# A change to a kernel

A Trainium2 kernel in Tile. Each change is traced through the code before it is run; then its result is given, and at the end why.

## The inputs

From the reference program:

~~~python
D_MODEL = 2048
BATCH = 1
SEQ = 256
DEPTH = 2
N_MIXERS = 2
N_A = (DEPTH + 1) // 2
N_B = DEPTH // 2
CHUNK = 128
A_WIDTH = D_MODEL
A_GROUPS = 16
A_GROUP_DIM = A_WIDTH // A_GROUPS
B_HEADS = 16
B_HEAD_DIM = D_MODEL // B_HEADS
Q_BLOCK = 128
FFN_HIDDEN = ((-(-8 * D_MODEL // 3) + 255) // 256) * 256
N_MOD = 6
EPS = 1e-6
kernel_name = "hybrid_sgu_fox_adaln_trunk"
_drawn_inputs = setup_inputs
def setup_inputs(seed: int = 0) -> dict:
    key = jax.random.key(seed)
    ks = jax.random.split(key, 24)
    D, F_H, AW = D_MODEL, FFN_HIDDEN, A_WIDTH
    nrm = lambda k, shape, s: jax.random.normal(k, shape, jnp.float32) * s
    x = nrm(ks[0], (BATCH, SEQ, D), 1.0)
    c = nrm(ks[1], (BATCH, D), 1.0)
    ada_w = nrm(ks[2], (DEPTH, D, N_MOD * D), 0.5 * D ** -0.5)
    ada_b = nrm(ks[3], (DEPTH, N_MOD * D), 0.02)
    norm_mix_g = 1.0 + nrm(ks[4], (DEPTH, D), 0.02)
    norm_ffn_g = 1.0 + nrm(ks[5], (DEPTH, D), 0.02)
    a_w_in = nrm(ks[6], (N_A, D, 2 * AW), D ** -0.5)
    a_b_in = nrm(ks[7], (N_A, 2 * AW), 0.02)
    a_ln_g = 1.0 + nrm(ks[8], (N_A, AW), 0.02)
    a_ln_b = nrm(ks[9], (N_A, AW), 0.02)
    a_w_s = nrm(ks[10], (N_A, A_GROUPS, CHUNK, CHUNK), CHUNK ** -0.5)
    a_b_s = 1.0 + nrm(ks[11], (N_A, A_GROUPS, CHUNK), 0.02)
    a_w_out = nrm(ks[12], (N_A, AW, D), AW ** -0.5)
    b_w_qkv = nrm(ks[13], (N_B, D, 3 * D), D ** -0.5)
    b_w_f = nrm(ks[14], (N_B, D, B_HEADS), 0.5 * D ** -0.5)
    b_w_in = jnp.concatenate([b_w_qkv, b_w_f], axis=-1)
    b_b_f = jax.random.uniform(ks[15], (N_B, B_HEADS), jnp.float32, 1.0, 6.0)
    b_w_out = nrm(ks[16], (N_B, D, D), D ** -0.5)
    ffn_w_gate = nrm(ks[17], (DEPTH, D, F_H), D ** -0.5)
    ffn_w_up = nrm(ks[18], (DEPTH, D, F_H), D ** -0.5)
    ffn_w_down = nrm(ks[19], (DEPTH, F_H, D), F_H ** -0.5)
    final_g = 1.0 + nrm(ks[20], (D,), 0.02)
    return {"x": x, "c": c, "ada_w": ada_w, "ada_b": ada_b,
            "norm_mix_g": norm_mix_g, "norm_ffn_g": norm_ffn_g,
            "a_w_in": a_w_in, "a_b_in": a_b_in, "a_ln_g": a_ln_g, "a_ln_b": a_ln_b,
            "a_w_s": a_w_s, "a_b_s": a_b_s, "a_w_out": a_w_out,
            "b_w_in": b_w_in, "b_b_f": b_b_f, "b_w_out": b_w_out,
            "ffn_w_gate": ffn_w_gate, "ffn_w_up": ffn_w_up, "ffn_w_down": ffn_w_down,
            "final_g": final_g}
def setup_inputs(seed=0):
    import zlib
    import numpy as np
    out = dict(_drawn_inputs(seed))
    spreads = {}
    factors = {'norm_mix_g': 8.0,
     'norm_ffn_g': 6.686,
     'a_b_in': 8.0,
     'a_ln_g': 8.0,
     'a_ln_b': 8.0,
     'a_b_s': 8.0,
     'final_g': 2.874}
    for name, (base, spread) in spreads.items():
        noise = np.random.default_rng([zlib.crc32(name.encode()), seed]).standard_normal(out[name].shape)
        drawn = base * np.exp(spread * noise) if base else spread * noise
        out[name] = __import__('jax').numpy.asarray(drawn.astype(out[name].dtype))
    for name, factor in factors.items():
        out[name] = (out[name] * factor).astype(out[name].dtype)
    return out
~~~

## The kernel

This version passes the check below.

~~~python
from contextlib import ExitStack
import concourse.bass as bass
import concourse.tile as tile
from concourse import mybir
from concourse._compat import with_exitstack
from concourse.masks import make_identity
F32 = mybir.dt.float32
F32R = mybir.dt.float32r
AF = mybir.ActivationFunctionType
ALU = mybir.AluOpType
AX = mybir.AxisListType
PSUM = bass.MemoryType.PSUM
DRAM = bass.MemoryType.DRAM
P = 128
D = 2048
T = 256
KT = D // P
FH = 5632
FG = FH // 512
NB = T // P
HEADS = 16
EPS = 1e-6
NEG = -3.0e38
SCALE = 1.0 / float(128.0**0.5)
SH1, SC1, G1, SH2, SC2, G2 = range(6)
@with_exitstack
def trunk_kernel(
    ctx: ExitStack,
    tc: tile.TileContext,
    x,
    c,
    ada_w,
    ada_b,
    norm_mix_g,
    norm_ffn_g,
    a_w_in,
    a_b_in,
    a_ln_g,
    a_ln_b,
    a_w_s,
    a_b_s,
    a_w_out,
    b_w_in,
    b_b_f,
    b_w_out,
    ffn_w_gate,
    ffn_w_up,
    ffn_w_down,
    final_g,
    out,
):
    nc = tc.nc
    const = ctx.enter_context(tc.tile_pool(name="const", bufs=1))
    hpool = ctx.enter_context(tc.tile_pool(name="hpool", bufs=4))
    mgp = ctx.enter_context(tc.tile_pool(name="mgp", bufs=4))
    rawp = ctx.enter_context(tc.tile_pool(name="rawp", bufs=5))
    hlp = ctx.enter_context(tc.tile_pool(name="hlp", bufs=4))
    accp = ctx.enter_context(tc.tile_pool(name="accp", bufs=2))
    tmp = ctx.enter_context(tc.tile_pool(name="tmp", bufs=1))
    small = ctx.enter_context(tc.tile_pool(name="small", bufs=4))
    psm = ctx.enter_context(tc.tile_pool(name="psm", bufs=6, space=PSUM))
    psx = ctx.enter_context(tc.tile_pool(name="psx", bufs=2, space=PSUM))
    dram = ctx.enter_context(tc.tile_pool(name="dram", bufs=1, space=DRAM))
    def misc():
        return psx.tile([P, 512], F32, tag="misc", name="misc")
    rows = mgp.tile([P, 16, P], F32, tag="mg", name="rows")
    rows_a, rows_b, rows_c = rows[:96, 0, :], [rows[:96, 1 + i, :] for i in range(2)], rows[:32, 3, :]
    c_row = rows[:16, 4, :]
    def rows_of(v):
        return v.rearrange("o (b p) -> (o b) p", p=P)
    ident = const.tile([P, P], F32, name="ident")
    make_identity(nc, ident)
    nc.sync.dma_start(out=c_row, in_=rows_of(c))
    xt = [mgp.tile([P, D], F32, tag="mg", name="xt") for _ in range(NB)]
    for t in range(NB):
        nc.sync.dma_start(out=xt[t], in_=x[0, P * t : P * t + P, :])
    for r0, n, v in (
        (0, 32, norm_mix_g),
        (32, 32, norm_ffn_g),
        (64, 16, a_b_in[:, 0:D]),
        (80, 16, final_g.rearrange("(o d) -> o d", o=1)),
    ):
        nc.gpsimd.dma_start(out=rows_a[r0 : r0 + n, :], in_=rows_of(v))
    for i in range(2):
        nc.gpsimd.dma_start(out=rows_b[i], in_=rows_of(ada_b[i : i + 1]))
    for i, v in enumerate((a_ln_g, a_ln_b)):
        nc.gpsimd.dma_start(out=rows_c[16 * i : 16 * i + 16, :], in_=rows_of(v))
    bf_col = const.tile([HEADS, 1], F32, name="bf_col")
    nc.gpsimd.dma_start(out=bf_col, in_=b_b_f.rearrange("o h -> h o"))
    fold = const.tile([P, P], F32, name="fold")
    nc.vector.tensor_reduce(
        out=fold[:, :32], in_=ident.rearrange("p (a j) -> p j a", a=4), axis=AX.X, op=ALU.add
    )
    for a in range(1, 4):
        nc.vector.tensor_copy(out=fold[:, 32 * a : 32 * a + 32], in_=fold[:, :32])
    ones = const.tile([P, P], F32, name="ones")
    nc.vector.memset(ones, 1.0)
    eps_col = const.tile([P, 1], F32, name="eps_col")
    nc.vector.memset(eps_col, EPS)
    cact = const.tile([P, KT], F32, name="cact")
    nc.scalar.activation(out=cact[:, 0:1], in_=eps_col, func=AF.Silu)
    pt = misc()
    nc.tensor.transpose(out=pt[:, :16], in_=c_row, identity=ident[:16, :16])
    nc.scalar.activation(out=cact, in_=pt[:, :16], func=AF.Silu)
    cols = const.tile([P, 96], F32, name="cols")
    cols = const.tile([P, 96], F32, name="cols")
    ln_cols = const.tile([P, 32], F32, name="ln_cols")
    lng_col, lnb_col = ln_cols[:, 0:16], ln_cols[:, 16:32]
    gain_mix = [cols[:, 16 * i : 16 + 16 * i] for i in range(2)]
    gain_ffn = [cols[:, 32 + 16 * i : 48 + 16 * i] for i in range(2)]
    bu_col = cols[:, 64:80]
    fg_col = cols[:, 80:96]
    mod = [const.tile([P, 96], F32, name=f"mod{i}") for i in range(2)]
    acol = [[const.tile([P, KT], F32, name=f"acol{i}_{j}") for j in range(2)] for i in range(2)]
    def table(dst, src):
        n = src.shape[0]
        pt = banks(1)[0]
        nc.tensor.transpose(out=pt[:, :n], in_=src, identity=ident[:n, :n])
        nc.vector.tensor_copy(out=dst, in_=pt[:, :n])
    ada_v = [ada_w[i].rearrange("(kt p) (v n) -> p kt v n", p=P, n=D) for i in range(2)]
    ada_acc = {}
    in_bank = [True]
    lo_last, paced = [], []
    summing = []
    places = []
    def ada_chunk(layer, v, b0, q):
        raw = places.pop(0) if places else rawp.tile([P, 4, 512], F32, tag="raw", name="raw")
        nc.sync.dma_start(
            out=raw, in_=ada_v[layer][:, 4 * q : 4 * q + 4, v, P * b0 : P * b0 + 512]
        )
        if q == 0:
            ada_acc[0] = (
                misc() if in_bank[0] else accp.tile([P, 512], F32, tag="acc", name="acc"),
                in_bank[0],
            )
        acc, banked = ada_acc[0]
        for k in range(4):
            kt = 4 * q + k
            if (layer, v, b0) in on_pe:
                with ExitStack() as order:
                    if behind:
                        order.enter_context(tc.issue_after(behind[-1].ins))
                    nc.tensor.matmul(
                        acc[32 * k : 32 * k + 32, :], lhsT=cact32[:, kt, :], rhs=raw[:, k, :],
                        start=(q == 0), stop=(q == 3), skip_group_check=True,
                    )
                continue
            with ExitStack() as order:
                if paced:
                    order.enter_context(tc.issue_after(lo_last[-2].ins))
                if kt == 0:
                    nc.vector.tensor_scalar(
                        out=acc, in0=raw[:, k, :], scalar1=cact[:, 0:1], scalar2=None,
                        op0=ALU.mult,
                    )
                else:
                    nc.vector.scalar_tensor_tensor(
                        out=acc, in0=raw[:, k, :], scalar=cact[:, kt : kt + 1], in1=acc,
                        op0=ALU.mult, op1=ALU.add,
                    )
        if q == 3:
            ada_sum(layer, v, b0, acc, banked)
    def ada_sum(layer, v, b0, acc, banked):
        red = small.tile([P, 4], F32, tag="red", bufs=2, name="red")
        if (layer, v, b0) in on_pe:
            kept = accp.tile([P, 512], F32, tag="acc", name="kept")
            summing[:] = [nc.scalar.copy(out=kept, in_=acc)]
            pt = misc()
            for b in range(4):
                nc.tensor.matmul(
                    pt[:, b : b + 1], lhsT=kept[:, P * b : P * b + P], rhs=ones[:, 0:1],
                    start=True, stop=True,
                )
            nc.vector.tensor_add(
                out=mod[layer][:, 16 * v + b0 : 16 * v + b0 + 4],
                in0=pt[:, 0:4], in1=mod[layer][:, 16 * v + b0 : 16 * v + b0 + 4],
            )
            return ada_col(layer, v, b0)
        if banked:
            kept = accp.tile([P, 512], F32, tag="acc", name="kept")
            nc.scalar.copy(out=kept, in_=acc)
            acc = kept
        pt = misc()
        for b in range(4):
            bs = slice(P * b, P * b + P)
            nc.tensor.transpose(out=pt[:, bs], in_=acc[:, bs], identity=ident)
        for b in range(4):
            junk = tmp.tile([P, T], F32, tag="t", bufs=5, name="junk")
            nc.scalar.activation(
                out=junk[:, :P], in_=pt[:, P * b : P * b + P], func=AF.Identity,
                accum_out=red[:, b : b + 1],
            )
        dst = mod[layer][:, 16 * v + b0 : 16 * v + b0 + 4]
        nc.vector.tensor_add(out=dst, in0=dst, in1=red)
        ada_col(layer, v, b0)
    def ada_col(layer, v, b0):
        dst = mod[layer][:, 16 * v + b0 : 16 * v + b0 + 4]
        half, what = divmod(v, 3)
        if what == 1:
            s = slice(b0, b0 + 4)
            nc.vector.scalar_tensor_tensor(
                out=acol[layer][half][:, s], in0=dst, scalar=1.0,
                in1=(gain_mix, gain_ffn)[half][layer][:, s], op0=ALU.add, op1=ALU.mult,
            )
        ready.add((layer, v, b0))
    on_pe = {(0, v, b) for v in (SH1, SC1) for b in range(0, KT, 4)}
    cact32 = const.tile([P, KT, 32], F32, name="cact32")
    nc.vector.memset(cact32, 0.0)
    nc.vector.tensor_copy(out=cact32[:, :, 0:1], in_=cact.rearrange("p (k o) -> p k o", o=1))
    ready = set()
    ada_todo = [
        (layer, v, b0, q)
        for layer in range(2) for half in range(2)
        for v, b0 in [(3 * half + w, b) for b in range(0, KT, 4) for w in range(2)]
        + [(3 * half + 2, b) for b in range(0, KT, 4)]
        for q in range(4)
    ]
    pump_at = [0.0]
    def ada_next():
        if ada_todo:
            ada_chunk(*ada_todo.pop(0))
    def pump(n):
        pump_at[0] += n
        while pump_at[0] >= 1.0:
            pump_at[0] -= 1.0
            ada_next()
    behind = []
    def whole_sets():
        while ada_todo and ada_todo[0][3]:
            ada_next()
    def between(last, rest):
        if not ada_todo:
            return
        if not rest:
            on_pe.add(ada_todo[0][:3])
        behind[:] = [last]
        for _ in range(3 if rest else 1):
            ada_next()
        behind.clear()
    def need(layer, v, b0):
        while (layer, v, b0) not in ready:
            ada_next()
    n_split = [0, 2]
    def split(out_hi, out_lo, src, eng=None):
        nc.scalar.copy(out=out_hi, in_=src)
        n_split[0] += 1
        if eng is None:
            eng = nc.gpsimd if n_split[0] % n_split[1] == 0 else nc.vector
        ins = eng.tensor_sub(out=out_lo, in0=src, in1=out_hi.bitcast(F32))
        if eng is nc.vector:
            lo_last.append(ins)
    hold = []
    def wchunk(view, k0, nk, c0):
        raw = rawp.tile([P, 4, 512], F32, tag="raw", name="raw")
        nc.sync.dma_start(out=raw[:, :nk, :], in_=view[:, k0 : k0 + nk, c0 : c0 + 512])
        parts = []
        for a in range(0, nk, 2):
            n = min(2, nk - a)
            hi = hlp.tile([P, 2, 512], F32R, tag="hi", name="hi")
            lo = hlp.tile([P, 2, 512], F32R, tag="lo", name="lo")
            with ExitStack() as order:
                behind, eng = hold.pop(0) if hold else ((), None)
                for ins in behind:
                    order.enter_context(tc.issue_after(ins.ins))
                split(hi[:, :n, :], lo[:, :n, :], raw[:, a : a + n, :], eng)
            parts.append((k0 + a, n, hi, lo))
        return parts
    last_mm, ada_first = [], [True]
    def mm_a(ps, parts, xs, first, last, fused=True, order="p"):
        steps = [(k0 + k, hi[:, k, :], lo[:, k, :]) for k0, n, hi, lo in parts for k in range(n)]
        if order == "p":
            runs = [(j, steps[a : a + 2]) for a in range(0, len(steps), 2) for j in range(4)]
        elif order == "k":
            runs = [(j, [st]) for st in steps for j in range(4)]
        else:
            runs = [(j, steps) for j in range(4)]
        for j, some in runs:
            js = slice(P * j, P * j + P)
            for kt, hi, lo in some:
                x, o, start = xs(kt), ps[j][:, 0:T], kt == first
                if fused:
                    nc.tensor.matmul(ps[j], lhsT=hi[:, js], rhs=x, start=start, stop=False)
                else:
                    nc.tensor.matmul(o, lhsT=hi[:, js], rhs=x[:, 0:T], start=start, stop=False)
                    nc.tensor.matmul(o, lhsT=hi[:, js], rhs=x[:, T:], start=False, stop=False)
                last_mm[:] = [
                    nc.tensor.matmul(
                        o, lhsT=lo[:, js], rhs=x[:, 0:T], start=False, stop=(kt == last)
                    )
                ]
    def mm_b(ps, parts, xs, first, last, fused=True, order="p"):
        for k0, n, hi, lo in parts:
            for t in range(NB):
                for k in range(n):
                    kt = k0 + k
                    xh = xs(kt)[:, P * t : P * t + P]
                    xl = xs(kt)[:, T + P * t : T + P * t + P]
                    nc.tensor.matmul(ps[t], lhsT=xh, rhs=hi[:, k, :], start=(kt == first), stop=False)
                    nc.tensor.matmul(ps[t], lhsT=xh, rhs=lo[:, k, :], start=False, stop=False)
                    last_mm[:] = [
                        nc.tensor.matmul(
                            ps[t], lhsT=xl, rhs=hi[:, k, :], start=False, stop=(kt == last)
                        )
                    ]
    def banks(n):
        return [psm.tile([P, 512], F32, tag="mm", name="mm") for _ in range(n)]
    def proj(
        mm, nbank, view, c0, xs, k0=0, k1=KT, rate=0.0, fused=True, head=False, tail=False,
        prep=None, also=None,
    ):
        ps = banks(nbank)
        for k in range(k0, k1, 4):
            if prep and k > k0:
                prep(k)
            parts = wchunk(view, k, min(4, k1 - k), c0)
            order = "k" if head and k == k0 else "j" if tail and k + 4 >= k1 else "p"
            mm(ps, parts, xs, k0, k1 - 1, fused, order)
            if not tail:
                behind[:] = last_mm if ada_first else []
                pump(rate)
                behind.clear()
                ada_first.clear()
            if also:
                also((k - k0) // 4)
        return ps
    def summed(ps):
        s = tmp.tile([P, T], F32, tag="t", bufs=5, name="us")
        nc.scalar.copy(out=s, in_=ps[:, T:])
        nc.vector.tensor_add(out=s, in0=ps[:, 0:T], in1=s)
        return s
    xT = const.tile([P, KT, T], F32, name="xT")
    ssq = const.tile([P, T], F32, name="ssq")
    rstd = const.tile([P, T], F32, name="rstd")
    def add_square(kt):
        if kt == 0:
            return ssq, nc.scalar.activation(out=ssq, in_=xT[:, kt, :], func=AF.Square)
        sq = tmp.tile([P, T], F32, tag="t", bufs=5, name="sq")
        ins = nc.scalar.activation(out=sq, in_=xT[:, kt, :], func=AF.Square)
        if kt < KT - 1:
            nc.gpsimd.tensor_add(out=ssq, in0=ssq, in1=sq)
        return sq, ins
    def rsqrt(y, ms, n, width):
        parts = y.shape[0]
        h = tmp.tile([P, T], F32, tag="t", bufs=5, name="nwt0")[:parts, :width]
        t = tmp.tile([P, T], F32, tag="t", bufs=5, name="nwt1")[:parts, :width]
        first = nc.scalar.activation(
            out=y, in_=ms, func=AF.Abs_reciprocal_sqrt, bias=eps_col[:parts], scale=1.0 / n
        )
        nc.vector.tensor_scalar(
            out=h, in0=ms, scalar1=-0.5 / n, scalar2=-0.5 * EPS, op0=ALU.mult, op1=ALU.add
        )
        nc.vector.tensor_mul(out=t, in0=y, in1=y)
        nc.vector.tensor_mul(out=t, in0=t, in1=h)
        last = nc.vector.scalar_tensor_tensor(
            out=y, in0=t, scalar=1.5, in1=y, op0=ALU.add, op1=ALU.mult
        )
        return first, last
    def load_table(func, after):
        nc.scalar.activation(out=rstd[:, 0:1], in_=after, func=func)
    def norm(sq, stt, square):
        between(last_mm[0], False)
        pn = misc()
        nc.tensor.matmul(pn[:, :T], lhsT=ones, rhs=ssq, start=True, stop=False)
        done = nc.tensor.matmul(pn[:, :T], lhsT=ones, rhs=sq, start=False, stop=True)
        between(done, True)
        table, newton = rsqrt(rstd, pn[:, :T], D, T)
        return [((stt, square), nc.vector), ((newton, table), nc.vector)]
    def head_start(first, prep):
        made = prep(0)
        hold[:] = first + [(made, nc.vector), (made, nc.vector)]
    def split_into(dst, src):
        nc.scalar.copy(out=dst[:, 0:T], in_=src)
        nc.vector.tensor_sub(out=dst[:, T:], in0=src, in1=dst[:, 0:T].bitcast(F32))
    scaled = []
    def modulate(h, k0, n, a, sh):
        ys = {}
        with tc.manual_schedule(engines={nc.vector.engine}):
            for kt in range(k0, k0 + n + 1):
                if kt < k0 + n:
                    y = ys[kt] = tmp.tile([P, T], F32, tag="t", bufs=5, name="xr")
                    ins = nc.vector.scalar_tensor_tensor(
                        out=y, in0=xT[:, kt, :], scalar=a[:, kt : kt + 1], in1=rstd,
                        op0=ALU.mult, op1=ALU.mult,
                    )
                    if kt == k0:
                        scaled[:] = [ins]
                    hi = nc.scalar.activation(
                        out=h(kt)[:, 0:T], in_=y, func=AF.Identity, bias=sh[:, kt : kt + 1]
                    )
                if kt > k0:
                    p = kt - 1
                    lo = nc.vector.scalar_tensor_tensor(
                        out=h(p)[:, T:], in0=ys[p], scalar=sh[:, p : p + 1],
                        in1=h(p)[:, 0:T].bitcast(F32), op0=ALU.add, op1=ALU.subtract,
                    )
        return hi, lo
    def prepare(layer, half, h):
        def prep(k):
            n = 4
            need(layer, 3 * half + 1, k)
            return modulate(h, k, n, acol[layer][half], vec(layer, SH1 + 3 * half))
        return prep
    def vec(layer, v):
        return mod[layer][:, 16 * v : 16 * v + 16]
    def residual(ps, c0, gate, stats, fused=True):
        for j in range(4):
            kt = c0 // P + j
            for half in (ps[j][:, 0:T], ps[j][:, T:])[: 1 + fused]:
                stt = nc.vector.scalar_tensor_tensor(
                    out=xT[:, kt, :], in0=half, scalar=gate[:, kt : kt + 1], in1=xT[:, kt, :],
                    op0=ALU.mult, op1=ALU.add,
                )
            sq, square = add_square(kt) if stats else (None, None)
        return sq, stt, square
    def new_half(name, dtype=F32R):
        return hpool.tile([P, 8, 2 * T], dtype, tag="h", name=name)
    def new_h(name):
        halves = [new_half(name) for _ in range(2)]
        return lambda kt: halves[kt // 8][:, kt % 8, :]
    x_ss = const.tile([P, NB], F32, name="x_ss")
    x_rs = const.tile([P, NB], F32, name="x_rs")
    early = new_half("early", F32)
    places += [early[:, 0:4, :], early[:, 4:8, :]]
    u = [mgp.tile([P, 8, T], F32, tag="mg", name="u")]
    junk = u[0].rearrange("p a b -> p (a b)")
    for t in range(NB):
        nc.scalar.activation(
            out=junk, in_=xt[t], func=AF.Square, accum_out=x_ss[:, t : t + 1]
        )
    rsqrt(x_rs, x_ss, D, NB)
    def x_columns(k0, k1):
        for k in range(k0, k1, 2):
            pt = banks(1)[0]
            for b in range(2):
                for t in range(NB):
                    nc.tensor.transpose(
                        out=pt[:, T * b + P * t : T * b + P * t + P],
                        in_=xt[t][:, P * (k + b) : P * (k + b) + P],
                        identity=ident,
                    )
            nc.vector.tensor_copy(
                out=xT[:, k : k + 2, :], in_=pt.rearrange("p (b t) -> p b t", b=2)
            )
    def x_scale():
        pt = banks(1)[0]
        for t in range(NB):
            nc.tensor.matmul(
                pt[:, P * t : P * t + P], lhsT=x_rs[:, t : t + 1].to_broadcast([P, P]),
                rhs=ident, start=True, stop=True,
            )
        nc.vector.tensor_copy(out=rstd, in_=pt[:, :T])
    with tc.manual_schedule(engines={nc.tensor.engine}):
        x_columns(0, 8)
        ada_next()
        x_columns(8, 12)
        ada_next()
        x_columns(12, 16)
        table(cols, rows_a)
        table(ln_cols, rows_c)
        ada_next()
        x_scale()
        for i in range(2):
            table(mod[i], rows_b[i])
        warm = banks(1)[0]
        def busy(n):
            for _ in range(n):
                nc.tensor.matmul(
                    warm, lhsT=ident, rhs=cact32.rearrange("p a b -> p (a b)"), start=True,
                    stop=True,
                )
        for n in (1, 1, 2, 1, 0):
            ada_next()
            busy(n)
        busy(3)
    win_v = a_w_in[0].rearrange("(kt p) n -> p kt n", p=P)
    hA = new_h("hA")
    u.append(mgp.tile([P, 8, T], F32, tag="mg", name="u"))
    v = [mgp.tile([P, D], F32, tag="mg", name="v") for _ in range(NB)]
    vst = [const.tile([P, 4, 6], F32, name=f"vst{t}") for t in range(NB)]
    def uv_rate(k0, last):
        return (1.5, 0.95, 0.95, last)[k0 // 4]
    def v_group(cg, k0, nk):
        ps = proj(mm_b, NB, win_v, D + 512 * cg, hA, k0, k0 + nk, uv_rate(k0, 1.2))
        for t in reversed(range(NB)):
            s = slice(512 * cg, 512 * cg + 512)
            dst = v[t][:, s]
            nc.vector.tensor_add(out=dst, in0=ps[t], in1=v[t if k0 else 0][:, s])
            if k0 + nk == KT:
                nc.scalar.activation(out=dst, in_=dst, func=AF.Gelu)
                nc.vector.bn_stats(out=vst[t][:, cg, :], in_=dst)
    def u_group(cg, k0, nk):
        ps = proj(mm_a, 4, win_v, 512 * cg, hA, k0, k0 + nk, uv_rate(k0, 0.95), fused=False)
        for j in range(4):
            b = 4 * cg + j
            dst = u[b // 8][:, b % 8, :]
            if k0 == 0:
                nc.scalar.activation(
                    out=dst, in_=ps[j][:, 0:T], func=AF.Identity, bias=bu_col[:, b : b + 1]
                )
            else:
                nc.vector.tensor_add(out=dst, in0=ps[j][:, 0:T], in1=dst)
    prep = prepare(0, 0, hA)
    made = prep(0)
    pre = new_half("pre", F32).rearrange("p a b -> p (a b)").rearrange("p (a d) -> p a d", a=2)
    with tc.issue_after(made[0].ins):
        nc.scalar.dma_start(
            out=v[0], in_=a_b_in[0:1, D : 2 * D].rearrange("o n -> (o n)").partition_broadcast(P)
        )
        nc.scalar.dma_start(
            out=pre[:, 1, :],
            in_=a_b_s[0:1].rearrange("o g t -> (o g t)").partition_broadcast(P),
        )
        nc.scalar.dma_start(
            out=pre[:, 0, :].rearrange("t (g s) -> t g s", s=P),
            in_=a_w_s[0].rearrange("g t s -> t g s"),
        )
    hold[:] = [((summing[0], scaled[0]), nc.vector)] + [(made, nc.vector)] * 3
    for k0, nk in ((0, 4), (4, 4), (8, 4), (12, 4)):
        if k0 == 4:
            wst = pre[:, 0, :].rearrange("t (g s) -> t g s", s=P)
            nc.gpsimd.affine_select(
                out=wst, in_=wst, pattern=[[0, 16], [-1, P]], compare_op=ALU.is_ge,
                fill=0.0, base=0, channel_multiplier=1,
            )
            for g0 in range(0, 16, 4):
                pt = misc()
                for g in range(4):
                    nc.tensor.transpose(
                        out=pt[:, P * g : P * g + P], in_=wst[:, g0 + g, :], identity=ident
                    )
                gs = slice(P * g0, P * g0 + 512)
                nc.scalar.copy(out=pre[:, 0, gs], in_=pt)
                pt = misc()
                nc.tensor.matmul(pt, lhsT=ones, rhs=pre[:, 0, gs], start=True, stop=True)
                for g in range(4):
                    ps1 = slice(P * (g0 + g), P * (g0 + g) + P)
                    nc.vector.scalar_tensor_tensor(
                        out=pre[:, 1, ps1], in0=pt[:, P * g : P * g + P],
                        scalar=lnb_col[:, g0 + g : g0 + g + 1], in1=pre[:, 1, ps1],
                        op0=ALU.mult, op1=ALU.add,
                    )
        for cg in range(4):
            v_group(cg, k0, nk)
        if k0 + nk == KT:
            break
        for cg in range(4):
            if cg == 3:
                prep(k0 + nk)
            u_group(cg, k0, nk)
    vmv = const.tile([P, NB, 2], F32, name="vmv")
    vrs = const.tile([P, NB], F32, name="vrs")
    vsh = const.tile([P, NB], F32, name="vsh")
    def v_stats():
        for t in range(NB):
            nc.vector.bn_aggr(out=vmv[:, t, :], in_=vst[t])
        rsqrt(vrs, vmv[:, :, 1], 1.0, NB)
        nc.vector.scalar_tensor_tensor(
            out=vsh, in0=vmv[:, :, 0], scalar=-1.0, in1=vrs, op0=ALU.mult, op1=ALU.mult
        )
    def v_norm(a):
        for t in range(NB):
            s = slice(a, a + 512)
            nc.scalar.activation(
                out=v[t][:, s], in_=v[t][:, s], func=AF.Identity, scale=vrs[:, t : t + 1],
                bias=vsh[:, t : t + 1],
            )
    sv = new_half("sv", F32).rearrange("p a (g t) -> p (a g) t", t=T)
    bs = pre[:, 1, :].rearrange("p (g t) -> p g t", t=P)
    def sgu(g0):
        pt = banks(1)[0]
        for g in range(g0, g0 + 2):
            for t in range(NB):
                o = T * (g - g0) + P * t
                nc.tensor.matmul(
                    pt[:, o : o + P],
                    lhsT=v[t][:, P * g : P * g + P],
                    rhs=pre[:, 0, P * g : P * g + P],
                    start=True,
                    stop=True,
                )
        for g in range(g0, g0 + 2):
            nc.vector.scalar_tensor_tensor(
                out=sv[:, g, :].rearrange("p (n t) -> p n t", n=NB),
                in0=pt[:, T * (g - g0) : T * (g - g0) + T].rearrange("p (n t) -> p n t", n=NB),
                scalar=lng_col[:, g : g + 1],
                in1=bs[:, g : g + 1, :].to_broadcast([P, NB, P]),
                op0=ALU.mult,
                op1=ALU.add,
            )
    def ublock(b):
        return u[b // 8][:, b % 8, :]
    def gate_u(b):
        nc.scalar.activation(out=ublock(b), in_=ublock(b), func=AF.Gelu)
        nc.vector.tensor_mul(out=ublock(b), in0=ublock(b), in1=sv[:, b, :])
    for cg in range(4):
        u_group(cg, 12, 4)
        if cg == 0:
            v_stats()
            for a in range(0, D, 512):
                v_norm(a)
            continue
        g0, g1 = ((0, 4), (4, 8), (8, 16))[cg - 1]
        for g in range(g0, g1, 2):
            sgu(g)
        for b in range(g0, g1):
            gate_u(b)
    yB = new_h("yB")
    for b in range(KT):
        split_into(yB(b), ublock(b))
    def out_proj(view, src, layer, rate):
        for cg in range(4):
            end = cg == 3
            if end:
                need(layer, G1, 12)
                whole_sets()
                load_table(AF.Abs_reciprocal_sqrt, xT[:, 4, 0:1])
            ps = proj(
                mm_a, 4, view, 512 * cg, src, rate=rate, fused=not end, head=cg == 0, tail=end
            )
            need(layer, G1, 12)
            done = residual(ps, 512 * cg, vec(layer, G1), True, not end)
        return norm(*done)
    first = out_proj(a_w_out[0].rearrange("(kt p) n -> p kt n", p=P), yB, 0, 1.0)
    def ffn(layer, h, kgroups, krate, rate, last, first):
        gv, uv, dv = (
            w[layer].rearrange("(kt p) n -> p kt n", p=P)
            for w in (ffn_w_gate, ffn_w_up, ffn_w_down)
        )
        accs = [
            mgp.tile([P, 8, T], F32, tag="mg", name="gu")[:, :, :] for _ in range(min(kgroups, 4))
        ]
        if kgroups > 4:
            more = new_half("gu", F32).rearrange("p a (b t) -> p (a b) t", t=T)
            accs += [more[:, 8 * i : 8 * i + 8, :] for i in range(kgroups - 4)]
        half = new_half("m")
        def place(n):
            if n < 2:
                return half[:, 4 * n : 4 * n + 4, :]
            return mgp.tile([P, 4, 2 * T], F32R, tag="mg", name="m")
        ms = []
        prep = prepare(layer, 1, h)
        head_start(first, prep)
        for kg in range(4 if kgroups else 0):
            for gi in range(kgroups):
                for w, view in enumerate((gv, uv)):
                    if gi == kgroups - 1 and w == 0 and kg < 3:
                        prep(4 * kg + 4)
                    ps = proj(
                        mm_a, 4, view, 512 * gi, h, 4 * kg, 4 * kg + 4, krate,
                        fused=False, head=kg == gi == w == 0,
                    )
                    for j in range(4):
                        dst = accs[gi][:, 4 * w + j, :]
                        if kg == 0:
                            nc.scalar.copy(out=dst, in_=ps[j][:, 0:T])
                        else:
                            nc.vector.tensor_add(out=dst, in0=ps[j][:, 0:T], in1=dst)
                if kg < 3:
                    continue
                ms.append(place(gi))
                for j in range(4):
                    gate = accs[gi][:, j, :]
                    nc.scalar.activation(out=gate, in_=gate, func=AF.Silu)
                    f = tmp.tile([P, T], F32, tag="t", bufs=5, name="mf")
                    nc.gpsimd.tensor_mul(out=f, in0=gate, in1=accs[gi][:, 4 + j, :])
                    split_into(ms[gi][:, j, :], f)
        n_split[1] = 6
        for pi, (g0, g1) in enumerate(((0, KG), (KG, FG))):
            for g in range(g0, g1 if pi or not kgroups else 0):
                if g == g0:
                    ms.clear()
                m = place(g - g0)
                ms.append(m)
                sg = tmp.tile([P, 4, T], F32, tag="sg", name="sg")
                start = g == 0
                ps = proj(
                    mm_a, 4, gv, 512 * g, h, rate=rate, head=start, prep=prep if start else None
                )
                for j in range(4):
                    s = summed(ps[j])
                    nc.scalar.activation(out=sg[:, j, :], in_=s, func=AF.Silu)
                ps = proj(mm_a, 4, uv, 512 * g, h, rate=rate)
                for j in range(4):
                    s = summed(ps[j])
                    f = tmp.tile([P, T], F32, tag="t", bufs=5, name="mf")
                    nc.gpsimd.tensor_mul(out=f, in0=s, in1=sg[:, j, :])
                    split_into(m[:, j, :], f)
            for cg in range(4):
                end = pi == 1 and cg == 3
                if end:
                    need(layer, G2, 12)
                    whole_sets()
                    load_table(AF.Abs_reciprocal_sqrt, xT[:, 4, 0:1])
                ps = proj(
                    mm_a, 4, dv, 512 * cg, lambda kt: ms[kt // 4 - g0][:, kt % 4, :],
                    4 * g0, 4 * g1, rate=rate, fused=not end, tail=end,
                )
                need(layer, G2, 12)
                done = residual(ps, 512 * cg, vec(layer, G2), pi == 1, not end)
                if last and pi == 1:
                    finish(cg, *done)
        return done
    RATE = 0.5
    KG = 6
    paced.append(True)
    hA = new_h("hA")
    first = norm(*ffn(0, hA, KG, 0.78, RATE, False, first))
    bin_v = b_w_in[0].rearrange("(kt p) n -> p kt n", p=P)
    hA = new_h("hA")
    prep = prepare(1, 0, hA)
    head_start(first, prep)
    def forget_weights():
        fsc = mgp.tile([P, 8, T], F32, tag="mg", name="fsc")
        wf = fsc[:, 4, :].rearrange("p (k h) -> p k h", h=HEADS)
        nc.sync.dma_start(out=wf, in_=bin_v[:, :, 3 * D : 3 * D + HEADS])
        wx = mgp.tile([P, KT, P], F32R, tag="mg", name="wx")
        nc.gpsimd.memset(wx.bitcast(F32), 0.0)
        nc.scalar.copy(out=wx[:, :, 0:HEADS], in_=wf)
        nc.vector.tensor_sub(
            out=wx[:, :, 32 : 32 + HEADS], in0=wf, in1=wx[:, :, 0:HEADS].bitcast(F32)
        )
        return fsc, wx
    fsc, wx = forget_weights()
    in_bank[0] = False
    def forget():
        pf = misc()
        for kt in range(KT):
            nc.tensor.matmul(
                pf, lhsT=wx[:, kt, :], rhs=hA(kt), start=(kt == 0), stop=(kt == KT - 1)
            )
        fq = fsc[:64, 5, :]
        nc.scalar.copy(out=fq, in_=pf[:64, T:])
        nc.vector.tensor_add(out=fq, in0=pf[:64, 0:T], in1=fq)
        pf = misc()
        nc.tensor.matmul(pf[:32, 0:T], lhsT=fold[:64, 0:32], rhs=fq, start=True, stop=True)
        H = HEADS
        fz, fe, fs, fp = (fsc[:H, i, :] for i in range(4))
        nc.scalar.activation(out=fz, in_=pf[:H, 0:T], func=AF.Identity, bias=bf_col)
        nc.scalar.activation(out=fe, in_=fz, func=AF.Abs)
        nc.scalar.activation(out=fe, in_=fe, func=AF.Exp, scale=-1.0)
        nc.vector.tensor_scalar_add(out=fs, in0=fe, scalar1=2.0)
        nc.vector.reciprocal(out=fs, in_=fs)
        nc.vector.tensor_mul(out=fs, in0=fs, in1=fe)
        nc.vector.tensor_mul(out=fe, in0=fs, in1=fs)
        nc.vector.tensor_scalar(
            out=fp, in0=fe, scalar1=1.0 / 17, scalar2=1.0 / 15, op0=ALU.mult, op1=ALU.add
        )
        for d in (13, 11, 9, 7, 5, 3, 1):
            nc.vector.tensor_mul(out=fp, in0=fp, in1=fe)
            nc.vector.tensor_scalar_add(out=fp, in0=fp, scalar1=1.0 / d)
        nc.vector.scalar_tensor_tensor(
            out=fp, in0=fp, scalar=2.0, in1=fs, op0=ALU.mult, op1=ALU.mult
        )
        nc.vector.scalar_tensor_tensor(
            out=fz, in0=fz, scalar=0.0, in1=fp, op0=ALU.min, op1=ALU.subtract
        )
        nc.vector.memset(fe, 0.0)
        nc.vector.tensor_tensor_scan(
            out=fs, data0=fz, data1=fe, initial=0.0, op0=ALU.add, op1=ALU.add
        )
        f_dram = dram.tile([H, T], F32, name="f_dram")
        nc.sync.dma_start(out=f_dram, in_=fs)
        fcol = const.tile([P, NB, H], F32, name="fcol")
        pt = misc()
        for t in range(NB):
            nc.tensor.transpose(
                out=pt[:, H * t : H * t + H], in_=fs[:, P * t : P * t + P], identity=ident[:H, :H]
            )
        nc.vector.tensor_copy(
            out=fcol, in_=pt[:, : NB * H].rearrange("p (t h) -> p t h", t=NB)
        )
        return fcol, f_dram
    oB = new_h("oB")
    pair = [None]
    def weights(h, j, qk, fb, fcol):
        s_ps = misc()
        if j % 2 == 0:
            pair[0] = tmp.tile([P, 8, P], F32, tag="sg", name="s")
        s = pair[0][:, 4 * (j % 2) : 4 * (j % 2) + 4, :]
        nc.gpsimd.memset(s[:, 1, :], NEG)
        for t in range(NB):
            w = P * (t + 1)
            nc.tensor.matmul(
                s_ps[:, T * t : T * t + w],
                lhsT=qk[:, j, P * t : P * t + P],
                rhs=qk[:, 4 + j, 0:w],
                start=True,
                stop=True,
            )
        sf = s.rearrange("p a b -> p (a b)")
        for t in range(NB):
            w = P * (t + 1)
            nc.vector.scalar_tensor_tensor(
                out=sf[:, T * t : T * t + w],
                in0=s_ps[:, T * t : T * t + w],
                scalar=fcol[:, t, h : h + 1],
                in1=fb[:, j, 0:w],
                op0=ALU.add,
                op1=ALU.subtract,
            )
        nc.gpsimd.affine_select(
            out=s[:, 0::3, :], in_=s[:, 0::3, :], pattern=[[0, 2], [-1, P]],
            compare_op=ALU.is_ge, fill=NEG, base=0, channel_multiplier=1,
        )
        nm = small.tile([P, NB], F32, tag="nm", name="nm")
        nc.vector.tensor_reduce(
            out=nm, in_=s.rearrange("p (t a) b -> p t (a b)", t=NB), axis=AX.X, op=ALU.max,
            negate=True,
        )
        rs = small.tile([P, NB], F32, tag="rs", name="rs")
        for t in range(NB):
            w = P * (t + 1)
            nc.scalar.activation(
                out=sf[:, T * t : T * t + w], in_=sf[:, T * t : T * t + w], func=AF.Exp,
                bias=nm[:, t : t + 1], accum_out=rs[:, t : t + 1],
            )
        ri = small.tile([P, NB], F32, tag="ri", name="ri")
        nc.vector.reciprocal(out=ri, in_=rs)
        for t in range(NB):
            w = P * (t + 1)
            nc.vector.tensor_scalar_mul(
                out=sf[:, T * t : T * t + w], in0=sf[:, T * t : T * t + w],
                scalar1=ri[:, t : t + 1],
            )
        p_ps = misc()
        for i, b in enumerate((0, 2, 3)):
            nc.tensor.transpose(out=p_ps[:, P * i : P * i + P], in_=s[:, b, :], identity=ident)
        nc.scalar.copy(out=qk[:, j, :], in_=p_ps[:, 0:T])
        nc.scalar.copy(out=qk[:, 4 + j, 0:P], in_=p_ps[:, T : T + P])
    def weighted(h, j, qk, vt):
        o_ps = misc()
        vs = slice(P * j, P * j + P)
        nc.tensor.matmul(
            o_ps[:, 0:T], lhsT=vt[:, 0, vs], rhs=qk[:, j, :], start=True, stop=False
        )
        nc.tensor.matmul(
            o_ps[:, P:T], lhsT=vt[:, 1, vs], rhs=qk[:, 4 + j, 0:P], start=False, stop=True
        )
        split_into(oB(h), o_ps[:, 0:T])
    for g in range(4):
        qk = mgp.tile([P, 8, T], F32, tag="mg", name="qk")
        for w, (off, scale) in enumerate(((0, SCALE), (D, 1.0))):
            start = g == w == 0
            ps = proj(
                mm_a, 4, bin_v, off + 512 * g, hA, rate=RATE, head=start,
                prep=prep if start else None,
            )
            for j in range(4):
                s = tmp.tile([P, T], F32, tag="t", bufs=5, name="us")
                nc.scalar.mul(out=s, in_=ps[j][:, T:], mul=scale)
                nc.vector.scalar_tensor_tensor(
                    out=qk[:, 4 * w + j, :], in0=ps[j][:, 0:T], scalar=scale, in1=s,
                    op0=ALU.mult, op1=ALU.add,
                )
            if start:
                fcol, f_dram = forget()
        vf = mgp.tile([P, 8, T], F32, tag="mg", name="vf")
        vt = vf[:, 0:4, :].rearrange("p (t a) b -> p t (a b)", t=NB)
        fb = vf[:, 4:8, :]
        nc.sync.dma_start(
            out=fb,
            in_=f_dram[4 * g : 4 * g + 4, :].rearrange("h t -> (h t)").partition_broadcast(P),
        )
        ps = proj(
            mm_b, NB, bin_v, 2 * D + 512 * g, hA, rate=RATE,
            also=lambda j: weights(4 * g + j, j, qk, fb, fcol),
        )
        for t in range(NB):
            nc.scalar.copy(out=vt[:, t, :], in_=ps[t])
        for j in range(4):
            weighted(4 * g + j, j, qk, vt)
    in_bank[0] = True
    first = out_proj(b_w_out[0].rearrange("(kt p) n -> p kt n", p=P), oB, 1, RATE)
    hA = new_h("hA")
    fin = {}
    def finish(cg, sq, *_):
        if cg == 0:
            o = new_half("ot", F32).rearrange("p a b -> p (a b)")
            fin["o"] = o.rearrange("p (t d) -> p t d", t=NB)
        if cg == 3:
            pr = misc()
            for t in range(NB):
                ts, rs = slice(P * t, P * t + P), slice(2 * t, 2 * t + 2)
                nc.tensor.matmul(pr[:, rs], lhsT=ssq[:, ts], rhs=ones[:, 0:2], start=True, stop=False)
                nc.tensor.matmul(pr[:, rs], lhsT=sq[:, ts], rhs=ones[:, 0:2], start=False, stop=True)
            fin["r"] = const.tile([P, 2 * NB], F32, name="rcol")
            with tc.manual_schedule(engines={nc.vector.engine}):
                rsqrt(fin["r"], pr[:, : 2 * NB], D, 2 * NB)
                for a in range(0, 1536, 512):
                    scale_rows(a, a + 512)
                rows_back(cg)
            send(1536, D)
        else:
            rows_back(cg)
    def send(a, b):
        for t in range(NB):
            nc.sync.dma_start(out=out[0, P * t : P * t + P, a:b], in_=fin["o"][:, t, a:b])
    def scale_rows(a, b):
        for t in range(NB):
            piece = fin["o"][:, t, a:b]
            nc.vector.tensor_scalar_mul(
                out=piece, in0=piece, scalar1=fin["r"][:, 2 * t : 2 * t + 1]
            )
        send(a, b)
    def rows_back(cg):
        for t in range(NB):
            pt = misc()
            for j in range(4):
                kt = 4 * cg + j
                y = tmp.tile([P, T], F32, tag="t", bufs=5, name="fy")[:, :P]
                nc.vector.tensor_scalar_mul(
                    out=y, in0=xT[:, kt, P * t : P * t + P], scalar1=fg_col[:, kt : kt + 1]
                )
                nc.tensor.transpose(out=pt[:, P * j : P * j + P], in_=y, identity=ident)
            dst = fin["o"][:, t, 512 * cg : 512 * cg + 512]
            if cg < 3:
                nc.scalar.copy(out=dst, in_=pt)
            else:
                nc.scalar.mul(out=dst, in_=pt, mul=fin["r"][:, 2 * t : 2 * t + 1])
    ffn(1, hA, 0, 0.0, RATE, True, first)
    assert not ada_todo
_INS = [
    "x", "c", "ada_w", "ada_b", "norm_mix_g", "norm_ffn_g", "a_w_in", "a_b_in", "a_ln_g",
    "a_ln_b", "a_w_s", "a_b_s", "a_w_out", "b_w_in", "b_b_f", "b_w_out", "ffn_w_gate",
    "ffn_w_up", "ffn_w_down", "final_g",
]
_OUTS = [((1, T, D), "float32")]
def kernel(**inputs):
    import numpy as _np
    import concourse.bacc as _bacc
    import concourse.tile as _tile
    from concourse import mybir as _mybir
    from concourse.bass_utils import run_bass_kernel_spmd as _run
    nc = _bacc.Bacc("TRN2", target_bir_lowering=False, num_devices=1)
    arrays, args = {}, []
    for name in _INS:
        a = _np.ascontiguousarray(inputs[name])
        arrays[f"in_{name}_dram"] = a
        args.append(
            nc.dram_tensor(
                f"in_{name}_dram", a.shape, _mybir.dt.from_np(a.dtype), kind="ExternalInput"
            ).ap()
        )
    for i, (shape, dtype) in enumerate(_OUTS):
        dt = _mybir.dt.from_np(_np.dtype(dtype))
        args.append(nc.dram_tensor(f"out_{i}_dram", shape, dt, kind="ExternalOutput").ap())
    with _tile.TileContext(nc, schedule_with_timeline_sim=True) as tc:
        trunk_kernel(tc, *args)
    r = _run(nc, [arrays], core_ids=[0])
    got = tuple(r.results[0][f"out_{i}_dram"] for i in range(len(_OUTS)))
    return got[0]
~~~

## The check

Each version is built for the chip and then run in the instruction-level simulator with its race detector on. The run must end, and the outputs must be finite and agree with the reference within bounds. A version can fail by a data race, a semaphore race, a deadlock, NaN or inf, wrong values, a read of memory that it has not written, or a refusal by the build. The simulator fills memory that was never written with NaN and refuses most reads of bytes that still belong to an earlier tile. Tile gives a tile its slot at its first write; tiles of one tag take their slots in the order in which the code first writes them, while other ready work may be reordered; a deadlock over slots is found when the kernel is built. The race detector takes semaphore waits and drains, with what follows from them, as order. Queue order serves between TensorE's matmuls and transposes, except in the row-tile case below; on another engine it does not order a compute instruction's write after an earlier compute instruction's read, whatever the distance. It also counts as data races, when nothing orders them, two engines on one PSUM bank and 32-partition quadrant, reads included; two matmuls from different row tiles of one tiling mode into one bank and quadrant; and two Pool instructions in which different Q7 cores both read or both write the same 16 partitions, the cores being counted from each operand's start partition. A wait on an engine's compute instruction covers its earlier compute instructions. Most reads of SBUF or PSUM bytes last written under another tensor's name are refused, padding included.

## Change 1, to the kernel above

~~~diff
--- before.py
+++ after.py
@@ -607,7 +607,7 @@
     yB = new_h("yB")
     for b in range(KT):
         split_into(yB(b), ublock(b))
-    def out_proj(view, src, layer, rate):
+    def out_proj(view, src, layer, rate, also=None):
         for cg in range(4):
             end = cg == 3
             if end:
@@ -615,7 +615,8 @@
                 whole_sets()
                 load_table(AF.Abs_reciprocal_sqrt, xT[:, 4, 0:1])
             ps = proj(
-                mm_a, 4, view, 512 * cg, src, rate=rate, fused=not end, head=cg == 0, tail=end
+                mm_a, 4, view, 512 * cg, src, rate=rate, fused=not end, head=cg == 0, tail=end,
+                also=also,
             )
             need(layer, G1, 12)
             done = residual(ps, 512 * cg, vec(layer, G1), True, not end)
@@ -837,13 +838,17 @@
             o_ps[:, P:T], lhsT=vt[:, 1, vs], rhs=qk[:, 4 + j, 0:P], start=False, stop=True
         )
         split_into(oB(h), o_ps[:, 0:T])
+    late = []
+    def next_head(_):
+        if late:
+            weighted(*late.pop(0))
     for g in range(4):
         qk = mgp.tile([P, 8, T], F32, tag="mg", name="qk")
         for w, (off, scale) in enumerate(((0, SCALE), (D, 1.0))):
             start = g == w == 0
             ps = proj(
                 mm_a, 4, bin_v, off + 512 * g, hA, rate=RATE, head=start,
-                prep=prep if start else None,
+                prep=prep if start else None, also=next_head,
             )
             for j in range(4):
                 s = tmp.tile([P, T], F32, tag="t", bufs=5, name="us")
@@ -867,10 +872,9 @@
         )
         for t in range(NB):
             nc.scalar.copy(out=vt[:, t, :], in_=ps[t])
-        for j in range(4):
-            weighted(4 * g + j, j, qk, vt)
+        late += [(4 * g + j, j, qk, vt) for j in range(4)]
     in_bank[0] = True
-    first = out_proj(b_w_out[0].rearrange("(kt p) n -> p kt n", p=P), oB, 1, RATE)
+    first = out_proj(b_w_out[0].rearrange("(kt p) n -> p kt n", p=P), oB, 1, RATE, next_head)
     hA = new_h("hA")
     fin = {}
     def finish(cg, sq, *_):
~~~

### Trace

**Step 1. The diff, hunk by hunk.**
- `out_proj(..., also=None)`: a new parameter. The layer 0 call does not pass it.
- `also=also` goes into `proj`, where `also` is called once per four-tile chunk.
- The loop `for j in range(4): weighted(...)` becomes `late += [...]`. A list `late` and a popper `next_head` are new. This touches `o_ps` (tag `misc`, pool `psx`, 2 slots), `qk` and `vf` (tag `mg`, 4 slots), and `oB` (two `h` tiles).
- The q and k projections of each `g` get `also=next_head`.
- The layer 1 `out_proj` call gets `next_head`, with `oB` as `src`.

**Step 2. When does `proj` call `also`?**
Per chunk the body is: `parts = wchunk(...)`, then `mm(ps, parts, xs, k0, k1 - 1, fused, order)`, then `pump(rate)` unless `tail`, then `if also: also((k - k0) // 4)`. So the call follows the chunk's matmuls in program order. With `k0=0, k1=KT=16` the chunks are k = 0, 4, 8, 12, which gives four calls per `proj`. `next_head` pops at most one entry per call.

**Step 3. Loop trips over g.**
g=0: `late` is empty, so all eight q and k calls do nothing. After the v projection, `late` holds heads 0 to 3.
g=1: the q projection pops heads 0, 1, 2, 3 after chunks 0, 4, 8, 12. The k projection pops nothing. `late` then receives heads 4 to 7.
g=2: the q projection pops 4 to 7, and 8 to 11 are added.
g=3: the q projection pops 8 to 11, and 12 to 15 are added.
After the loop, `late` holds exactly heads 12, 13, 14 and 15. Each entry carries its own `qk` and `vt` objects, so rebinding those names in the next trip does not alter what is read.

**Step 4. Do `qk` and `vf` of trip g survive until the late reads?**
`weighted` reads `vt[:, 0, vs]`, `vt[:, 1, vs]`, `qk[:, j, :]` and `qk[:, 4 + j, 0:P]`. In trip g+1 the new `qk` is first written after the q `proj` returns, by `nc.vector.scalar_tensor_tensor(out=qk[:, 4 * w + j, :]`. All four pops have been traced by then. The `mg` slots are `fsc`, `wx`, `qk0`, `vf0` in trip 0. `fsc` and `wx` have their last reads in `forget()`, so `qk1` and `vf1` take their places. In trip 2, `qk0` and `vf0` are already finished. Four slots are enough, and no cycle appears.

The score rows are not overwritten early either: `weights` of trip g+1 writes that trip's own `qk`. This part closes.

**Step 5. Can the moved `misc` tiles deadlock `psx`?**
In the attention loop `in_bank[0] = False`, so a new ada accumulator started there is in `accp`, and `o_ps` is a short-lived tile. In `out_proj`, `in_bank[0] = True`, so an ada accumulator can hold one slot over four `ada_chunk` calls while `o_ps` takes the other. Each `o_ps` ends with the two reads in `split_into`, which wait only on earlier work: matmuls on `vt` and `qk`. The same shape occurs with several `misc` tiles and an open accumulator in the `k0 == 4` block. Slots come from a free pool, so the second slot can be reused repeatedly. No wait of `o_ps` points at the accumulator's later chunks, so nothing circular follows.

**Step 6. Are operands and accumulation legal?**
`weighted` itself is unchanged: `start=True` over columns 0 to 255, then an accumulating matmul on 128 to 255 in the same bank. Being interleaved with the `ps` matmuls does no harm, because `o_ps` occupies its own bank, and the PSUM page of the Trainium skill limits the clearing of written-bits to the bank and quadrants that a starting matmul writes.

**Step 7. Are heads 12 to 15 in `oB` before `out_proj` reads them?**
`out_proj` runs `proj(mm_a, 4, view, 512 * cg, src, ...)` with `src = oB`. Inside, `mm_a` takes `x = xs(kt)`, that is `oB(kt)`, for the kt of the chunk.
For cg=0:
- chunk k=0 reads `oB(0)` to `oB(3)`, all written in trip g=1. Then `also` writes head 12.
- chunk k=4 reads `oB(4)` to `oB(7)`. Then head 13 is written.
- chunk k=8 reads `oB(8)` to `oB(11)`, written in trip g=3. Then head 14 is written.
- chunk k=12 reads `oB(12)`, `oB(13)`, `oB(14)` and `oB(15)`. Only afterwards does `also(3)` pop head 15.

So `nc.tensor.matmul(ps[j], lhsT=hi[:, js], rhs=x, ...)` with kt=15 is traced before `split_into(oB(15), o_ps[:, 0:T])`. Three pops precede the chunk that needs four heads.

**Step 8. Could reordering or dependency tracking rescue this?**
Tile derives dependencies from program order. A read traced before a write makes the later write wait for the read, not the reverse. So every legal schedule runs the kt=15 matmul of cg=0 before head 15 is stored. There is also no other writer: `oB(h)` is written only in `weighted`, once per h.

**Step 9. What do those bytes hold?**
`oB(15)` is `halves[1][:, 7, :]` of an `h` tile. The tile already has its slot, since heads 8 to 14 write other blocks of it, so there is no question of a missing slot. `hpool` has 4 slots, and earlier `h` tiles (`early`, `pre`, `sv`, `yB`, the FFN's `hA`, `gu` and `m`) have passed through them. Block 7 therefore still holds an earlier tile's data under another name. The check refuses such a read. Had the bytes never been written they would be NaN, but the read itself comes first. Because write follows read with a semaphore, the two accesses are ordered and no data race is reported.

**Step 10. Remaining places.**
For cg=1 to 3, `late` is empty and `oB(15)` is written by then, so those reads would be right. The layer 0 `out_proj` receives `also=None` and is unchanged. `assert not ada_todo` is unaffected, since the pump counts are the same. In the last group (cg=3, `tail`) `also` does nothing.

**Step 11. Weighing.**
The build should go through: no space grows, no operand rule is broken, and no slot cycle was found. The one fault is off by one chunk: head 15 is produced after the chunk k=12 that consumes it in cg=0. It is met on every schedule. The simulator is expected to stop at the kt=15 matmul of the second `out_proj`, reading block 7 of the second `oB` half while it holds an earlier tile's bytes.

Verdict before the run: it reads memory that it has not written, or goes out of bounds (chance of passing: 2 in 100).

### Result

The version read memory that it had not written, or went out of bounds.

~~~text
RuntimeError: Attempt to read data for sbuf tensor oB_11892 (id: 1436) accessed memory that's potentially conflicting with
  - m_3590 (line 416, id: 432)
~~~

## Trying a fix

Step 7 found it: `oB_11892` is the half of `oB` that holds block 15, and `m_3590` is the earlier `h` tile whose bytes remain there. One pop is missing before chunk k=12 of cg=0; `next_head(None)` after the g loop supplies it and keeps the other three interleaved.

~~~diff
--- before.py
+++ after.py
@@ -874,4 +874,5 @@
             nc.scalar.copy(out=vt[:, t, :], in_=ps[t])
         late += [(4 * g + j, j, qk, vt) for j in range(4)]
+    next_head(None)
     in_bank[0] = True
     first = out_proj(b_w_out[0].rearrange("(kt p) n -> p kt n", p=P), oB, 1, RATE, next_head)
~~~

Head 12 is now written before `out_proj`, and heads 13, 14 and 15 after its chunks k=0, 4 and 8, so all four precede the reads of chunk k=12. No tile or tag is added; one `o_ps` only moves earlier, where `misc` tiles were already taken. The remaining risk is a fault later in the run that the refused read hid, such as values after layer 1's projection, and it looks small. Chance of passing: 92 in 100.

The patched version passed the check.

The pass confirms that head 15 is stored before chunk k=12 reads it, and that the build and values hold in the simulator (not run on a chip). The patch cures the fault; it gives up only head 12's place between chunks of `out_proj`. The forecast's "one `o_ps` only moves earlier" is false: heads 13, 14 and 15 each move one chunk earlier too.

## Why change 1 failed

A read takes what the writes traced before it have stored, and here the only write of block 7 in the second half of `oB`, which is head 15, was traced later than the first read. The rule comes from the code's order, with the refusal from the check. Before the change, `for j in range(4): weighted(4 * g + j, j, qk, vt)` finished all heads before `out_proj`. A chip would be harmed (not run): that matmul would use stale data.

The trace in hindsight. The trace's verdict was right, and step 7 decided it by counting three pops before the chunk that needs four heads. One detail of step 5 is false: no ada accumulator is open when the `if k0 == 4:` block is traced, because 8 earlier chunks and eight calls of `pump(1.5)` make 20 chunks, which are five whole sets. The shape that step meant occurs in `norm`, where `between(last_mm[0], False)` opens an accumulator before `pn = misc()`. The verdict did not rest on it. Step 9 left the earlier owner of the slot among several tiles; the result names it as `m`. The patched version's pass settles, for the simulator, that operands and `misc` slots hold, as steps 5 and 6 argued. The trace named no second fault, and none showed.

To carry over. When producers are deferred into a callback that runs after each chunk of the consumer, count how many have run before the first chunk that reads their outputs, because the callback after that chunk comes too late.
